# A change to a kernel

A Trainium2 kernel in raw Bass. Each change is traced through the code before it is run; then its result is given, and at the end why.

## The inputs

From the reference program:

~~~python
D_MODEL = 1024
BATCH = 1
SEQ = 256
DEPTH = 2
N_A_LAYERS = DEPTH // 2
N_B_LAYERS = DEPTH - N_A_LAYERS
N_DENSE = (DEPTH + 1) // 2
N_MOE = DEPTH // 2
HGRN_HEADS = 8
HGRN_HEAD_DIM = D_MODEL // HGRN_HEADS
HGRN_CHUNK = 64
NSA_HEADS = 16
NSA_KV_HEADS = 4
NSA_HPG = NSA_HEADS // NSA_KV_HEADS
NSA_HEAD_DIM = D_MODEL // NSA_HEADS
N_BRANCH = 3
CMP_BLOCK = 32
CMP_STRIDE = 16
CMP_HIDDEN = 256
SLC_BLOCK = 64
SLC_TOP = 16
WINDOW = 512
Q_BLOCK = 128
REL_BUCKETS = 32
REL_MAX_DIST = 2048
FFN_DIM = 2816
N_EXPERTS = 8
TOP_K = 2
EXPERT_DIM = 3584
NORM_EPS = 1e-6
NEG_INF = -1e30
FORCE_BONUS = 1e4
kernel_name = "hybrid_hgrn2_nsa_yoco_moe"
_drawn_inputs = setup_inputs
def setup_inputs(seed: int = 0) -> dict:
    key = jax.random.key(seed)
    ks = jax.random.split(key, 32)
    f32 = jnp.float32
    H, dh, G = NSA_HEADS, NSA_HEAD_DIM, NSA_KV_HEADS
    def nrm(k, shape, fan_in):
        return jax.random.normal(k, shape, f32) * fan_in ** -0.5
    def gain(k, shape):
        return 1.0 + 0.02 * jax.random.normal(k, shape, f32)
    return {
        'x': jax.random.normal(ks[0], (BATCH, SEQ, D_MODEL), f32),
        'norm_mix_g': gain(ks[1], (DEPTH, D_MODEL)),
        'norm_ffn_g': gain(ks[2], (DEPTH, D_MODEL)),
        'a_w_in': nrm(ks[3], (N_A_LAYERS, D_MODEL, 4 * D_MODEL), D_MODEL),
        'a_w_out': nrm(ks[4], (N_A_LAYERS, D_MODEL, D_MODEL), D_MODEL),
        'a_onorm_g': gain(ks[5], (N_A_LAYERS, HGRN_HEAD_DIM)),
        'lb_param': 0.1 * jax.random.normal(ks[6], (DEPTH, D_MODEL), f32),
        'kv_norm_g': gain(ks[7], (D_MODEL,)),
        'w_kv': nrm(ks[8], (D_MODEL, N_BRANCH * 2 * G * dh), D_MODEL),
        'k_norm_g': gain(ks[9], (N_BRANCH, dh)),
        'cmp_pos_k': 0.02 * jax.random.normal(ks[10], (CMP_BLOCK, dh), f32),
        'cmp_w1_k': nrm(ks[11], (CMP_BLOCK * dh, CMP_HIDDEN), CMP_BLOCK * dh),
        'cmp_w2_k': nrm(ks[12], (CMP_HIDDEN, dh), CMP_HIDDEN),
        'cmp_pos_v': 0.02 * jax.random.normal(ks[13], (CMP_BLOCK, dh), f32),
        'cmp_w1_v': nrm(ks[14], (CMP_BLOCK * dh, CMP_HIDDEN), CMP_BLOCK * dh),
        'cmp_w2_v': nrm(ks[15], (CMP_HIDDEN, dh), CMP_HIDDEN),
        'b_w_in': nrm(ks[16], (N_B_LAYERS, D_MODEL, H * dh + N_BRANCH * H), D_MODEL),
        'b_w_out': nrm(ks[17], (N_B_LAYERS, H * dh, D_MODEL), H * dh),
        'b_qnorm_g': gain(ks[18], (N_B_LAYERS, dh)),
        'rel_bias': 0.2 * jax.random.normal(ks[19], (REL_BUCKETS, H), f32),
        'ffn_w_gu': nrm(ks[20], (N_DENSE, D_MODEL, 2 * FFN_DIM), D_MODEL),
        'ffn_w_down': nrm(ks[21], (N_DENSE, FFN_DIM, D_MODEL), FFN_DIM),
        'moe_router': nrm(ks[22], (N_MOE, D_MODEL, N_EXPERTS), D_MODEL),
        'moe_w_gu': nrm(ks[23], (N_MOE, N_EXPERTS, D_MODEL, 2 * EXPERT_DIM), D_MODEL),
        'moe_w_down': nrm(ks[24], (N_MOE, N_EXPERTS, EXPERT_DIM, D_MODEL), EXPERT_DIM),
    }
def setup_inputs(seed=0):
    import zlib
    import numpy as np
    out = dict(_drawn_inputs(seed))
    spreads = {}
    factors = {'kv_norm_g': 5.87,
     'k_norm_g': 4.062,
     'cmp_pos_k': 22.76,
     'cmp_pos_v': 35.645,
     'b_qnorm_g': 3.703}
    for name, (base, spread) in spreads.items():
        noise = np.random.default_rng([zlib.crc32(name.encode()), seed]).standard_normal(out[name].shape)
        drawn = base * np.exp(spread * noise) if base else spread * noise
        out[name] = __import__('jax').numpy.asarray(drawn.astype(out[name].dtype))
    for name, factor in factors.items():
        out[name] = (out[name] * factor).astype(out[name].dtype)
    return out
~~~

## The kernel

This version passes the check below. Parts that the changes do not touch are left out, as marked.

~~~python
import math
from contextlib import ExitStack
import numpy as np
import concourse.bass as bass
from concourse import mybir
F32 = mybir.dt.float32
F32R = mybir.dt.float32r
I32 = mybir.dt.int32
U32 = mybir.dt.uint32
ALU = mybir.AluOpType
ACT = mybir.ActivationFunctionType
AX = mybir.AxisListType
P = 128
D = 1024
KC = D // P
T = 256
TT = T // P
BANKS = 8
RING, SLOT = 6, 2048
PAIRS = 3
HEADS_A = 8
CH = 32
NCH = T // CH
MID = CH // 2 - 1
FFN = 2816
FK = FFN // P
HB, G, HP, DH = 16, 4, 4, 64
CMP, STRIDE, HID = 32, 16, 256
NCMP = T // STRIDE - 1
BUCKETS, MAXDIST = 32, 2048
NEG = -1e30
E, ED = 8, 3584
# ... lines 33 to 69 left out
def layout(c):
    at, out = 0, {}
    for k, v in c.items():
        out[k] = (at, v.shape[1])
        at += v.shape[1]
    return out, at
def bias_tables():
    dist = T - 1 - np.arange(2 * T)
    win = np.zeros((BUCKETS + 1, 2 * T), np.float32)
    win[:BUCKETS] = (bucket(dist)[None, :] == np.arange(BUCKETS)[:, None]) & (dist >= 0)
    win[BUCKETS] = np.where(dist >= 0, 0.0, NEG)
    dist = (np.arange(T)[None, :] - STRIDE * np.arange(NCMP)[:, None] - (CMP - 1)).reshape(-1)
    cmp = np.zeros((BUCKETS + 1, NCMP * T), np.float32)
    cmp[:BUCKETS] = (bucket(dist)[None, :] == np.arange(BUCKETS)[:, None]) & (dist >= 0)
    cmp[BUCKETS] = np.where(dist >= 0, 0.0, NEG)
    return np.concatenate([win, cmp], axis=1)
ROW_MIX, ROW_FFN, ROW_KV, ROW_LB = 0, 2 * KC, 4 * KC, 5 * KC
ROW_O, ROW_Q, ROW_K, ROW_POS = 7 * KC, 7 * KC + 1, 7 * KC + 2, 7 * KC + 5
ROWS = ROW_POS + 2 * CMP * DH // P
def job_table():
    used, jobs, turn = [0] * BANKS, {}, [0]
    def job(name, bank=None, among=range(BANKS)):
        if bank is None:
            bank = among[turn[0] % len(among)]
            turn[0] += 1
        jobs[name] = (bank, used[bank])
        used[bank] += 1
# ... lines 97 to 106 stand in the diff
        for a in range(2):
            job(("KH", tt, a))
    for tt in range(TT):
        for a in range(2):
            job(("O", tt, a), a)
        for c in range(NCH // TT):
# ... lines 113 to 115 left out
    turn[0] = 0
# ... lines 117 to 120 left out
    job(("sum", 1))
# ... lines 122 to 125 left out
    for tt in range(TT):
# ... lines 127 to 129 left out
    turn[0] = 0
# ... lines 131 to 147 left out
    for tt in range(TT):
# ... lines 149 to 157 left out
    turn[0] = 0
# ... lines 159 to 208 left out
def trunk(nc, ins, out):
    J, JBASE, JTURN, JPER = job_table()
    HALVES, RAW, RAW_BASE, PAIR, PAIR_BASE = stream_table()
    CPOS, CWIDTH = layout(constants())
    ctx = ExitStack()
    with ctx:
        def sb(name, shape, dt=F32):
            return ctx.enter_context(nc.sbuf_tensor(name, shape, dt))
        def sem(name):
            return ctx.enter_context(nc.semaphore(name))
# ... lines 219 to 221 left out
        x_hi = sb("x_hi", [P, KC * T], F32R)
        x_lo = sb("x_lo", [P, KC * T], F32R)
# ... lines 224 to 226 left out
        hT = sb("hT", [P, KC, T])
        xn = sb("xn", [P, KC, T])
        const = sb("const", [P, CWIDTH])
        cols = sb("cols", [P, ROWS])
        rstd = sb("rstd", [P, T])
        eps = sb("eps", [P, 1])
        w_router = sb("w_router", [P, KC, E])
        w_gate = sb("w_gate", [P, KC, 3 * HB])
        w2 = sb("w2", [P, 2, 2, 2, DH])
        tb = sb("tb", [BUCKETS + 1, HB])
        AR = 15500
        arena = sb("arena", [P, AR])
        ps = ctx.enter_context(nc.psum_tensor("ps", [P, BANKS, 512], F32))
        scratch = nc.dram_tensor("bias_rows", (P, HB, T + P), F32, kind="Internal")
        def K(name):
            at, n = CPOS[name]
            return const[:, at:at + n]
        def area(at, *shape, parts=P):
            n = int(np.prod(shape))
            assert at + n <= AR, (at, n)
            v = arena[0:parts, at:at + n]
            if len(shape) == 1:
                return v
            letters = "abcd"[:len(shape)]
            return v.rearrange(f"p ({' '.join(letters)}) -> p {' '.join(letters)}",
# ... lines 252 to 257 stand in the diff
        QS, KE = area(8192, KC, T), area(10240, KC, T)
        VA = area(12288, TT, D)
        GA = silu_g
        AM = area(0, TT, HEADS_A, P)
        KH = area(2048, TT, HEADS_A, P)
        ST = xn[:, :, :].rearrange("p (s a) t -> p s (a t)", s=2).rearrange("p s (h e) -> p s h e", e=P)
        OA = KE
        OSQ, ORS = KM, QM
        dec = area(14336, KC * NCH)
        lbs = area(14336 + KC * NCH, 3, KC)
        HF = area(0, 2, 512)
        SG = area(1024, 2, 512)
        OH = area(2048, 2 * T + NCMP * T, parts=BUCKETS + 1)
        biasrow = area(6400, 2 * T, parts=HB)
        OT = xn
        QT = area(0, KC, T)
# ... lines 274 to 276 left out
        RC = area(7168, 2, CMP // 2, G * NCMP)
# ... lines 278 to 316 left out
        pick = area(10258, ITEMS, TURNS * E)
        prod = area(10642, ITEMS, TURNS * E)
        poscand = area(11026, TT, TURNS * E)
        route_f = area(11074, ITEMS)
        route = area(11090, 2 * ITEMS).bitcast(I32)
        lgT = area(11122, T, parts=E)
# ... lines 323 to 329 stand in the diff
        hi_ready = [sem(f"hi_ready{m}") for m in range(PAIRS)]
        lo_ready = [sem(f"lo_ready{m}") for m in range(PAIRS)]
        half_used, w1_used = sem("half_used"), sem("w1_used")
        x_hi_ready, x_lo_ready, hid_hi, hid_lo = sem("x_hi_ready"), sem("x_lo_ready"), sem("hid_hi"), sem("hid_lo")
        squared, rstd_ready, xn_ready = sem("squared"), sem("rstd_ready"), sem("xn_ready")
        act_step, dve_step, pool_step = sem("act_step"), sem("dve_step"), sem("pool_step")
        lb_diff, lb_ready, fgate_ready = sem("lb_diff"), sem("lb_ready"), sem("fgate_ready")
        logf_ready, k_ready, cum_ready = sem("logf_ready"), sem("k_ready"), sem("cum_ready")
        mid_ready, end_ready = sem("mid_ready"), sem("end_ready")
        exp_qm, exp_km, exp_qs, exp_ke, dec_ready = [sem(n) for n in ("exp_qm", "exp_km", "exp_qs", "exp_ke", "dec_ready")]
        km_ready, ke_ready, am_zero = sem("km_ready"), sem("ke_ready"), sem("am_zero")
        state_used = sem("state_used")
        osq_ready, ors_ready, oa_ready = sem("osq_ready"), sem("ors_ready"), sem("oa_ready")
        down_used = sem("down_used")
        rows_out, bias_in, p2_ready = sem("rows_out"), sem("bias_in"), sem("p2_ready")
        xkv_ready, shifted, keys_copied, rc_ready = sem("xkv_ready"), sem("shifted"), sem("keys_copied"), sem("rc_ready")
        gelu_ready, sq_b, rs_b, norm_b, gates_ready = [sem(n) for n in ("gelu_ready", "sq_b", "rs_b", "norm_b", "gates_ready")]
        pc_shift, pc_exp, pc_ready = sem("pc_shift"), sem("pc_exp"), sem("pc_ready")
        row_max, exp_done, weight_ready, p_ready, pv_done = [sem(n) for n in ("row_max", "exp_done", "weight_ready", "p_ready", "pv_done")]
        top_diff, top_sig, mask_ready = sem("top_diff"), sem("top_sig"), sem("mask_ready")
        counted, routed = sem("counted"), sem("routed")
        zeroed = sem("zeroed")
        cur_ready, sel_ready, xg_hi_ready, h_ready = [sem(n) for n in ("cur_ready", "sel_ready", "xg_hi_ready", "h_ready")]
        stored = sem("stored")
        def free_bank(eng, job):
            b, k = J[job]
            if k:
                eng.wait_ge(bank_free[b], k)
            return b
        def filled(eng, job):
            b, k = J[job]
            eng.wait_ge(bank_full[b], k + 1)
            return b
        def evacuated(eng, job):
            b, k = J[job]
            eng.wait_ge(bank_free[b], k + 1)
# ... lines 366 to 377 left out
        SPLIT = [n for n in HALVES if n in PAIR]
        PAIR_USER = {m: [n for n in SPLIT if PAIR[n][0] == m] for m in range(PAIRS)}
        def make_hi(eng, name):
            src = raw_arrived(eng, name)
            m, k = PAIR[name]
            if k:
                halves_used(eng, PAIR_USER[m][k - 1])
            eng.activation(w_hi[:, m, :], src, ACT.Copy).then_inc(hi_ready[m], 1)
        def make_lo(eng, name):
            m, k = PAIR[name]
            eng.wait_ge(hi_ready[m], k + 1)
            eng.tensor_tensor(w_lo[:, m, :], ring[:, RAW[name][0], :], w_hi[:, m, :].bitcast(F32), ALU.subtract).then_inc(lo_ready[m], 1)
# ... lines 390 to 406 left out
        for m, (kind, j, half) in enumerate(ITEM):
# ... lines 408 to 417 left out
        def item_hi(eng, m, i):
            item_arrived(eng, m, i)
            eng.activation(w_hi[:, m % PAIRS, :], ring[:, m % RING, :], ACT.Copy).then_inc(hi_ready[m % PAIRS], 1)
        def item_lo(eng, m, i):
            eng.wait_ge(hi_ready[m % PAIRS], pair_count(m, i) + 1)
            eng.tensor_tensor(w_lo[:, m % PAIRS, :], ring[:, m % RING, :], w_hi[:, m % PAIRS, :].bitcast(F32),
                              ALU.subtract).then_inc(lo_ready[m % PAIRS], 1)
        def item_refill_hi(eng, m, i):
            item_half_used(eng, m, i)
            n = m + PAIRS
            item_hi(eng, n % PER_ITEM, i + n // PER_ITEM)
        def item_refill_lo(eng, m, i):
            n = m + PAIRS
# ... lines 431 to 434 left out
        def state_read(eng, c):
            if (c + 1) % (NCH // TT) == 0:
                filled(eng, ("O", c // (NCH // TT), 1))
            else:
                eng.wait_ge(state_used, sum(x % (NCH // TT) != NCH // TT - 1 for x in range(1, c + 1)))
        CMP_AT = [2 + HB // 2 * tt for tt in range(TT)]
        units = [(tt, h) for tt in range(TT) for h in range(HB)]
        def pv_release(eng, u):
            if u % 8 == 7:
                filled(eng, ("OT", u // 8))
            else:
                eng.wait_ge(pv_done, u - u // 8 + 1)
# ... lines 447 to 453 stand in the diff
            which = {"q": 0, "f": 1, "i": 2, "g": 3}
            def columns(w, a, n=512):
                return w.rearrange("(k p) n -> p k n", p=P)[:, :, a:a + n]
            def slot_read(old):
                if old in PAIR:
                    sp.wait_ge(lo_ready[PAIR[old][0]], PAIR[old][1] + 1)
                elif old[1] % 2 == 0:
# ... lines 461 to 469 stand in the diff
                kind, c = name
                by_cols = ring[:, s, :].rearrange("p (k n) -> p k n", k=KC)
                by_rows = ring[:, s, :].rearrange("p (k n) -> p k n", k=2)
                if kind in which:
                    sp.dma_start(by_cols, columns(w_in, which[kind] * D + 256 * c, 256)).then_inc(slot_ready[s], 16)
                elif kind == "mixA":
                    sp.dma_start(by_cols, columns(w_out_a, 256 * c, 256)).then_inc(slot_ready[s], 16)
                elif kind in ("ga", "up"):
                    at = (FFN if kind == "up" else 0) + 256 * c
                    sp.dma_start(by_cols, columns(gu, at, 256)).then_inc(slot_ready[s], 16)
                elif kind == "dn":
                    sp.dma_start(by_rows, down[256 * c:256 * c + 256, :].rearrange("(k p) n -> p k n", p=P)).then_inc(slot_ready[s], 16)
                elif kind in ("kv0", "k", "v"):
                    at = 512 * c + (256 if kind == "v" else 0) if kind != "kv0" else 256 * c
                    sp.dma_start(by_cols, columns(kv, at, 256)).then_inc(slot_ready[s], 16)
                elif kind == "qB":
                    sp.dma_start(by_cols, columns(w_b, 256 * c, 256)).then_inc(slot_ready[s], 16)
                elif kind == "w1":
                    w1 = ins["cmp_w1_k" if c < 2 else "cmp_w1_v"].rearrange("(a k p) n -> a p k n", a=2, p=P)
                    sp.dma_start(by_cols, w1[c % 2]).then_inc(slot_ready[s], 16)
                else:
                    sp.dma_start(by_cols, columns(w_out_b, 256 * c, 256)).then_inc(slot_ready[s], 16)
            e_gu, e_down = ins["moe_w_gu"][0], ins["moe_w_down"][0]
            def load_item(i, e, slot_free):
                w_gu = e_gu[bass.ds(e, 1)].rearrange("o (k p) n -> p (o k) n", p=P)
                w_dn = e_down[bass.ds(e, 1)].rearrange("o (c k p) n -> p (o c) k n", p=P, k=2)
                for m, (kind, j, half) in enumerate(ITEM):
# ... lines 497 to 501 left out
                    else:
                        at = (ED if kind == "up" else 0) + 512 * j
                        sp.dma_start(ring[:, s, :].rearrange("p (k n) -> p k n", k=4),
                                     w_gu[:, 4 * half:4 * half + 4, at:at + 512]).then_inc(slot_ready[s], 16)
            def after_dense(m, i):
# ... lines 507 to 509 left out
                else:
                    sp.wait_ge(lo_ready[(m - RING) % PAIRS], pair_count(m - RING, 0) + 1)
            def after_item(m, i):
                n, i = (m - RING, i) if m >= RING else (m - RING + PER_ITEM, i - 1)
                sp.wait_ge(lo_ready[n % PAIRS], pair_count(n, i) + 1)
# ... lines 515 to 517 left out
            sp.wait_ge(routed, 1)
# ... lines 519 to 523 left out
            for m in range(PAIRS):
                after_item(m, n_items)
                sp.dma_start(ring[:, m, 0:16], e_gu[0, 0:P, 0:16]).then_inc(slot_ready[m], 16)
# ... lines 527 to 532 left out
        def _(pool):
            pool.memset(tb[BUCKETS:BUCKETS + 1, :], 1.0).then_inc(ones_row, 1)
            pool.wait_ge(ones_row, 1)
            for b in range(4):
# ... lines 537 to 539 left out
                pool.tensor_scalar(v, v, -1.0, 1.0, ALU.mult, ALU.add).then_inc(k_ready, 1)
            pool.wait_ge(k_ready, 4)
            for b in range(4):
                v = slice(2 * b, 2 * b + 2)
                pool.wait_ge(exp_km, b + 1)
                pool.tensor_tensor(KM[:, v, :], KM[:, v, :], FG[:, v, :], ALU.mult).then_inc(km_ready, 1)
                pool.wait_ge(exp_ke, b + 1)
                pool.tensor_tensor(KE[:, v, :], KE[:, v, :], FG[:, v, :], ALU.mult).then_inc(ke_ready, 1)
# ... lines 548 to 551 left out
            pool.dma_start(OH, ins["bias_onehot"]).then_inc(onehot_loaded, 16)
# ... lines 553 to 556 left out
            pool.dma_start(scratch.ap().rearrange("p h x -> h p x"),
                           biasrow[:, 0:row].unsqueeze(1).to_broadcast([HB, P, row])).then_inc(rows_out, 16)
            pool.wait_ge(rows_out, 16)
            pool.dma_start(BD, bass.AP(scratch, P - 1, [[HB * row - 1, P], [row, HB], [1, T]])).then_inc(bias_in, 16)
            for s in range(2):
                evacuated(pool, ("kv0", s))
                for par in range(2):
                    for gp in range(2):
                        dst = X2[DH * par:DH * par + DH, s, :, :].rearrange("p (j r) t -> p r j t", r=2)[:, gp, :, 0:T - par]
                        src = raw0[DH * gp:DH * gp + DH, 2 * s:2 * s + 2, par:T]
                        pool.dma_start(dst, src).then_inc(shifted, 16)
# ... lines 568 to 573 left out
            for u, (tt, h) in enumerate(units):
                pool.wait_ge(weight_ready, u + 1)
                v = LB[:, u % (LAG + 1), 1, 0:P * (tt + 1)]
                pool.tensor_scalar(v, v, RW[:, u, 1:2], None, ALU.mult).then_inc(p2_ready, 1)
# ... lines 578 to 581 left out
        def heads_out(act, n):
            k = filled(act, ("OT", n))
            tt, j = n // 2, n % 2
            act.activation(OT[:, 4 * j:4 * j + 4, P * tt:P * tt + P], ps[:, k, :].rearrange("p (c t) -> p c t", c=4),
                           ACT.Copy).then_inc(bank_free[k], 1)
        @block.scalar
        def _(act):
            steps = [0]
            def link(ins_):
# ... lines 591 to 616 stand in the diff
                for b in range(4):
                    evacuated(act, (sources, b))
                    act.activation(xn[:, 2 * b:2 * b + 2, :], hT[:, 2 * b:2 * b + 2, :], ACT.Square).then_inc(squared, 1)
                meanwhile()
                b = filled(act, ("sum", s))
                act.activation(rstd[:, :], ps[:, b, 0:T], ACT.Ln, bias=eps[:, :], scale=1.0 / D).then_inc(bank_free[b], 1)
                evacuated(act, ("sum", s))
                act.activation(rstd[:, :], rstd[:, :], ACT.Exp, scale=-0.5).then_inc(rstd_ready, 1)
            def x_hi_of(v):
# ... lines 626 to 639 stand in the diff
                               ACT.Sigmoid).then_inc(bank_free[k], 1)
                refill(make_hi, act, ("f", b))
            act.preload_act_table_set("natural_log_exp_and_others")
            for b in range(4):
                act.wait_ge(fgate_ready, 2 * b + 2)
                act.activation(QM[:, 2 * b:2 * b + 2, :], FG[:, 2 * b:2 * b + 2, :], ACT.Ln).then_inc(logf_ready, 1)
            for b in range(4):
                k = filled(act, ("i", b))
                act.activation(VA[:, :, 256 * b:256 * b + 256], ps[:, k, :].rearrange("p (a n) -> p a n", a=TT), ACT.Copy).then_inc(bank_free[k], 1)
                refill(make_hi, act, ("i", b))
                v = slice(2 * b, 2 * b + 2)
                act.wait_ge(cum_ready, 2 * b + 2)
                act.activation(QS[:, v, :], BC[:, v, :], ACT.Exp).then_inc(exp_qs, 1)
                act.wait_ge(mid_ready, b + 1)
                act.activation(KM[:, v, :], QM[:, v, :], ACT.Exp, scale=-1.0).then_inc(exp_km, 1)
                act.wait_ge(exp_km, b + 1)
                act.activation(QM[:, v, :], QM[:, v, :], ACT.Exp).then_inc(exp_qm, 1)
                act.wait_ge(end_ready, b + 1)
                act.activation(KE[:, v, :], KE[:, v, :], ACT.Exp).then_inc(exp_ke, 1)
            ends = BC.rearrange("p h (c w) -> p (h c) w", w=CH)[:, :, CH - 1:CH]
            act.activation(dec.rearrange("p (n o) -> p n o", o=1), ends, ACT.Exp).then_inc(dec_ready, 1)
# ... lines 661 to 670 left out
            for tt in range(TT):
                for a in range(2):
                    k = filled(act, ("KH", tt, a))
                    act.activation(KH[:, tt, 4 * a:4 * a + 4, :], ps[:, k, :].rearrange("p (h d) -> p h d", h=4),
                                   ACT.Copy).then_inc(bank_free[k], 1)
            for tt in range(TT):
                for a in range(2):
                    k = filled(act, ("O", tt, a))
                    src = ps[:, k, :].rearrange("p (h t) -> p h t", h=4)
                    act.activation(OSQ[:, 4 * a:4 * a + 4, P * tt:P * tt + P], src, ACT.Square).then_inc(osq_ready, 1)
                    act.activation(OA[:, 4 * a:4 * a + 4, P * tt:P * tt + P], src, ACT.Copy).then_inc(bank_free[k], 1)
            for b in range(4):
                k = filled(act, ("osum", b))
                act.activation(ORS[:, 2 * b:2 * b + 2, :], ps[:, k, :].rearrange("p (h t) -> p h t", h=2), ACT.Ln,
                               bias=eps[:, :], scale=1.0 / P).then_inc(bank_free[k], 1)
            for b in range(4):
                evacuated(act, ("osum", b))
                act.activation(ORS[:, 2 * b:2 * b + 2, :], ORS[:, 2 * b:2 * b + 2, :], ACT.Exp, scale=-0.5).then_inc(ors_ready, 1)
# ... lines 689 to 716 left out
            for br in (1, 2):
# ... lines 718 to 726 left out
                act.activation(ksq[br - 1], ps[:, k, :].rearrange("p (j t) -> p j t", j=2), ACT.Ln, bias=eps[:, :],
                               scale=1.0 / DH).then_inc(bank_free[k], 1)
# ... lines 729 to 739 left out
            for b in range(4):
                k = filled(act, ("qsum", b))
                act.activation(qsq[:, 2 * b:2 * b + 2, :], ps[:, k, :].rearrange("p (c t) -> p c t", c=2), ACT.Ln, bias=eps[:, :],
                               scale=1.0 / DH).then_inc(bank_free[k], 1)
# ... lines 744 to 802 left out
            act.activation(tw[:, :, 2:3], tw[:, :, 0:1], ACT.Sigmoid, scale=-1.0).then_inc(top_sig, 1)
            act.preload_act_table_set("silu_and_others")
            for n in range(4):
                k = filled(act, ("xtok", n))
                act.activation(xtok[:, n // 2, 512 * (n % 2):512 * (n % 2) + 512], ps[:, k, :], ACT.Copy).then_inc(bank_free[k], 1)
            def gathered_hi(n):
                act.activation(xg_hi[:, 4 * n:4 * n + 4, :], ps[:, 6 + n, :].rearrange("p (c t) -> p c t", c=4), ACT.Copy).then_inc(xg_hi_ready, 1)
# ... lines 810 to 812 left out
            for n in range(4):
                k = filled(act, ("htok", n))
                act.activation(acc[:, n // 2, 512 * (n % 2):512 * (n % 2) + 512], ps[:, k, :], ACT.Copy).then_inc(bank_free[k], 1)
            act.wait_ge(counted, 1)
            n_items = act.value_load(route[0:1, ITEMS:ITEMS + 1], min_val=E, max_val=ITEMS - 1)
            with act.Fori(0, n_items) as i:
                def hidden_hi(j):
# ... lines 820 to 823 left out
                    act.activation(hid[:, j % 2, 0, :], ps[:, b, :], ACT.Copy).then_inc(hid_hi, 1)
                for m, (kind, j, half) in enumerate(ITEM):
                    if m == PER_ITEM - 1:
                        b, k = bank_count(("y", 1), i)
                        act.wait_ge(bank_full[b], k + 1)
                        act.activation(yt[:, 512:D], ps[:, b, :], ACT.Copy).then_inc(bank_free[b], 1)
# ... lines 830 to 843 left out
                        gathered_hi(half)
        @block.vector
        def _(dve):
            steps = [0]
            def link(ins_):
                steps[0] += 1
# ... lines 850 to 864 stand in the diff
            def x_lo_of(v):
# ... lines 866 to 877 stand in the diff
                            dve.scalar_tensor_tensor(xn[:, c, :], hT[:, c, :], cols[:, gain + c:gain + c + 1], rstd[:, :],
# ... lines 879 to 890 stand in the diff
                evacuated(dve, ("f", h // 2))
                dve.tensor_scalar(FG[:, h, :], FG[:, h, :], lbs[:, 2, h:h + 1], lbs[:, 1, h:h + 1], ALU.mult, ALU.add).then_inc(fgate_ready, 1)
                if h % 2 == 1:
                    refill(make_lo, dve, ("f", h // 2))
            mids = BC.rearrange("p h (c w) -> p (h c) w", w=CH)
# ... lines 896 to 898 left out
            for b in range(4):
                dve.wait_ge(logf_ready, b + 1)
                for h in (2 * b, 2 * b + 1):
                    dve.tensor_tensor_scan(BC[:, h, :], K("restart"), QM[:, h, :], 0.0, ALU.mult, ALU.add).then_inc(cum_ready, 1)
# ... lines 903 to 906 left out
                refill(make_lo, dve, ("i", b))
            for b in range(4):
                refill(make_lo, dve, ("g", b))
            for b in range(4):
# ... lines 911 to 914 left out
                src = ps[:, k, :].rearrange("p (h t) -> p h t", h=2)
                link(dve.tensor_tensor(QM[:, v, :], QM[:, v, :], src, ALU.mult))
                dve.tensor_tensor(QS[:, v, :], QS[:, v, :], src, ALU.mult).then_inc(bank_free[k], 1)
# ... lines 918 to 1006 left out
            for s in range(2):
                dve.wait_ge(shifted, 16 * 4 * (s + 1) if s == 1 else 16 * 8)
                for g in range(G):
                    src = X2[:, s, g, :]
                    src = bass.AP(src.tensor, src.offset, [src.ap[0], [2, CMP // 2], [STRIDE, NCMP]])
                    at = ROW_POS + s * CMP // 2
# ... lines 1013 to 1159 left out
            with dve.Fori(0, n_items) as i:
# ... lines 1161 to 1165 left out
                def hidden_lo(j):
                    b, k = bank_count(("hT", j), i)
                    dve.wait_ge(hid_hi, FFN // 256 + i * NPAIR + j + 1)
                    dve.tensor_tensor(hid[:, j % 2, 1, :], ps[:, b, :], hid[:, j % 2, 0, :].bitcast(F32), ALU.subtract).then_inc(bank_free[b], 1)
                for m, (kind, j, half) in enumerate(ITEM):
# ... lines 1171 to 1177 left out
                    if kind == "up" and half == 1:
# ... lines 1179 to 1184 left out
                        dve.tensor_tensor(HM[:, j % 2, :], SU[:, j % 2, :], ps[:, b, :], ALU.mult).then_inc(bank_free[b], 1)
# ... lines 1186 to 1203 left out
                        dve.wait_ge(xg_hi_ready, 2 * i + half + 3)
                        gathered_lo(half)
            for n in range(4):
                added(n, n_items)
        @block.tensor
        def _(pe):
# ... lines 1210 to 1232 stand in the diff
                mm(o, w[0], x[0], start, False, **kw)
                mm(o, w[0], x[1], False, False, **kw)
                return mm(o, w[1], x[0], False, stop, **kw)
            def parts(pair, f):
                return [f(v) for v in pair]
            def x_part(c, tokens=slice(0, T)):
                return [v[:, T * c + tokens.start:T * c + tokens.stop] for v in (x_hi, x_lo)]
            x_pieces = [0]
            def project(name, wait_x):
                slot, k = PAIR[name]
                b = free_bank(pe, name)
                def sweep(weights, part, first, final):
                    for m in range(2):
                        for c in range(KC):
                            if wait_x and m == 0 and c % 2 == 0 and weights is w_hi:
                                pe.wait_ge(x_lo_ready if part else x_hi_ready, x_pieces[0] + c // 2 + 1)
                            last = mm(ps[:, b, T * m:T * m + T], weights[:, slot, 256 * c + P * m:256 * c + P * m + P], x_part(c)[part],
                                      first and m == 0 and c == 0, final and m == 1 and c == KC - 1, skip_group_check=True)
                    return last
                pe.wait_ge(hi_ready[slot], k + 1)
                sweep(w_hi, 0, True, False)
                sweep(w_hi, 1, False, False)
                pe.wait_ge(lo_ready[slot], k + 1)
                sweep(w_lo, 0, False, True).then_inc(bank_full[b], 1)
                if wait_x:
                    x_pieces[0] += 4
            def project_tokens(name):
                pair = pair_ready(pe, name)
                b = free_bank(pe, name)
                for tt in range(TT):
                    for c in range(KC):
                        w = [v[:, 256 * c:256 * c + 256] for v in pair]
                        last = split_product(ps[:, b, 256 * tt:256 * tt + 256], x_part(c, slice(P * tt, P * tt + P)), w, c == 0, c == KC - 1)
                last.then_inc(bank_full[b], 1)
# ... lines 1267 to 1274 stand in the diff
                for b in range(4):
                    project((name, b), False)
            for b in range(4):
                evacuated(pe, ("q", b))
            pe.wait_ge(km_ready, 4)
            pe.wait_ge(ke_ready, 4)
            for tt in range(TT):
                for a in range(2):
                    b = free_bank(pe, ("A", tt, a))
# ... lines 1284 to 1287 left out
                for a in range(2):
                    b = free_bank(pe, ("KH", tt, a))
                    for n in range(4):
                        last = pe.transpose(ps[:, b, P * n:P * n + P], KE[:, 4 * a + n, P * tt:P * tt + P], ident)
# ... lines 1292 to 1295 left out
            for tt in range(TT):
# ... lines 1297 to 1303 left out
                for c in range(per):
# ... lines 1305 to 1313 left out
                    if gc >= 1:
                        for a in range(2):
                            evacuated(pe, ("U", gc - 1, a))
                        for h in range(HEADS_A):
                            b = banks[h // 4]
                            at = P * (h % 4) + CH * c
# ... lines 1320 to 1358 left out
            for tt in range(TT):
                b = free_bank(pe, ("biasc", tt))
                for n in range(NCMP):
                    at = 2 * T + n * T + P * tt
# ... lines 1363 to 1434 left out
            def turned(u):
# ... lines 1436 to 1439 left out
                for br in range(2):
                    for s in range(tt + 1):
                        at = P * ((tt + 1) * br + s)
                        last = pe.transpose(ps[:, b, at:at + P], LB[:, u % (LAG + 1), br, P * s:P * s + P], ident)
                last.then_inc(bank_full[b], 1)
            def values(u):
# ... lines 1446 to 1453 left out
                at = P * (h // 2 % 4)
                o = ps[half, b, at:at + P]
                mm(o, VC[:, DH * g:DH * g + DH], PCT[:, n % 2, P * hp:P * hp + P], True, False)
                for br in range(2):
                    for s in range(tt + 1):
                        at = P * ((tt + 1) * br + s)
# ... lines 1460 to 1475 left out
                if s > LAG:
                    values(s - LAG - 1)
            for n in range(4):
                evacuated(pe, ("OT", n))
            dense("mixB")
# ... lines 1481 to 1487 stand in the diff
            b = free_bank(pe, ("router",))
            for tt in range(TT):
                last = pe.transpose(ps[:, b, E * tt:E * tt + E], lgT[:, P * tt:P * tt + P], ident[0:E, 0:E])
            last.then_inc(bank_full[b], 1)
            def to_tokens(name, src):
                for n in range(4):
                    b = free_bank(pe, (name, n))
                    for c in range(4):
                        last = pe.transpose(ps[:, b, P * c:P * c + P], src[:, 4 * (n % 2) + c, P * (n // 2):P * (n // 2) + P], ident)
                    last.then_inc(bank_full[b], 1)
            pe.wait_ge(mask_ready, 1)
            b = free_bank(pe, ("rank",))
# ... lines 1500 to 1520 left out
            with pe.Fori(0, n_items) as i:
# ... lines 1522 to 1528 left out
                def high(m):
                    pe.wait_ge(hi_ready[m % PAIRS], pair_count(m, i) + 1)
                    return w_hi[:, m % PAIRS, :]
                def low(m):
                    pe.wait_ge(lo_ready[m % PAIRS], pair_count(m, i) + 1)
# ... lines 1534 to 1545 left out
                for m, (kind, j, half) in enumerate(ITEM):
                    if kind == "dn":
# ... lines 1548 to 1553 left out
                        for c in (2 * half, 2 * half + 1):
                            for part in range(2):
                                for n in range(2):
                                    b = JTURN[("y", n)][0]
                                    at = D * (c % 2) + 512 * n
# ... lines 1559 to 1561 left out
                        for c in (2 * half, 2 * half + 1):
                            for n in range(2):
                                b = JTURN[("y", n)][0]
                                at = D * (c % 2) + 512 * n
# ... lines 1566 to 1608 left out
def kernel(**inputs):
# ... lines 1610 to 1614 left out
    arrays, ins = {}, {}
# ... lines 1616 to 1618 left out
    for name, a in given.items():
        arrays[f"in_{name}"] = a
        ins[name] = nc.dram_tensor(f"in_{name}", a.shape, _mybir.dt.from_np(a.dtype), kind="ExternalInput").ap()
# ... lines 1622 to 1625 left out
~~~

## The check

Each version is built for the chip and then run in the instruction-level simulator with its race detector on. The run must end, and the outputs must be finite and agree with the reference within bounds. A version can fail by a data race, a semaphore race, a deadlock, NaN or inf, wrong values, a read of memory that it has not written, or a refusal by the build. The simulator fills memory that was never written with NaN and refuses most reads of bytes that still belong to an earlier tile.

## Change 1, to the kernel above

~~~diff
--- before.py
+++ after.py
@@ -97,10 +97,11 @@
     for b in range(4):
         job(("xT", b))
     job(("rows", 0))
-    job(("sum", 0))
     for name in ("f", "i", "g", "q"):
         for b in range(4):
             job((name, b))
+            if (name, b) == ("f", 0):
+                job(("rows", 1))
     for tt in range(TT):
         for a in range(2):
             job(("A", tt, a))
@@ -252,6 +253,9 @@
                                **{x: s for x, s in zip(letters[1:], shape[1:])})
         x_in = area(0, TT, D)
         rows = area(2048, P)
+        x_sq = area(2176, D)
+        x_unit = area(3200, TT, D)
+        x_ssq, x_rstd = area(5248, TT), area(5250, TT)
         FG = area(0, KC, T)
         BC = area(2048, KC, T)
         QM, KM = area(4096, KC, T), area(6144, KC, T)
@@ -323,7 +327,9 @@
         bank_full = [sem(f"bank_full{b}") for b in range(BANKS)]
         bank_free = [sem(f"bank_free{b}") for b in range(BANKS)]
         slot_ready = [sem(f"slot_ready{s}") for s in range(RING)]
-        x_loaded, const_loaded = sem("x_loaded"), sem("const_loaded")
+        x_loaded, const_loaded = [sem(f"x_loaded{tt}") for tt in range(TT)], sem("const_loaded")
+        gains_loaded, ident_loaded, x_rstd_ready, x_unit_ready = sem("gains_loaded"), sem("ident_loaded"), sem("x_rstd_ready"), sem("x_unit_ready")
+        unit_turned = sem("unit_turned")
         rows_loaded, small_loaded = sem("rows_loaded"), sem("small_loaded")
         onehot_loaded, ones_row = sem("onehot_loaded"), sem("ones_row")
         eps_set = sem("eps_set")
@@ -447,7 +453,8 @@
         block = ctx.enter_context(nc.Block())
         @block.sync
         def _(sp):
-            sp.dma_start(x_in, ins["x"][0].rearrange("(a p) d -> p a d", p=P)).then_inc(x_loaded, 16)
+            for tt in range(TT):
+                sp.dma_start(x_in[:, tt, :], ins["x"][0, P * tt:P * tt + P, :]).then_inc(x_loaded[tt], 16)
             w_in, w_out_a = ins["a_w_in"][0], ins["a_w_out"][0]
             gu, down = ins["ffn_w_gu"][0], ins["ffn_w_down"][0]
             kv, w_b, w_out_b = ins["w_kv"], ins["b_w_in"][0], ins["b_w_out"][0]
@@ -461,9 +468,30 @@
                     sp.wait_ge(w1_used, old[1] // 2 + 1)
                 else:
                     filled(sp, ("hid", old[1] // 2))
-            sp.wait_ge(rows_loaded, 16 * 11)
+            def small_loads():
+                def row_load(at, src):
+                    sp.dma_start(rows[at:at + src.shape[0], 0:src.shape[1]], src).then_inc(rows_loaded, 16)
+                sp.dma_start(const[:, 2 * P:CWIDTH], ins["tables"][:, 2 * P:CWIDTH]).then_inc(const_loaded, 16)
+                row_load(ROW_FFN, ins["norm_ffn_g"].rearrange("l (k p) -> (l k) p", p=P))
+                row_load(ROW_KV, ins["kv_norm_g"].rearrange("(k p) -> k p", p=P))
+                row_load(ROW_LB, ins["lb_param"].rearrange("l (k p) -> (l k) p", p=P))
+                row_load(ROW_O, ins["a_onorm_g"])
+                for half in range(2):
+                    for at, src in ((ROW_Q, ins["b_qnorm_g"]), (ROW_K, ins["k_norm_g"])):
+                        n = src.shape[0]
+                        sp.dma_start(rows[at:at + n, DH * half:DH * half + DH], src).then_inc(rows_loaded, 16)
+                row_load(ROW_POS, ins["cmp_pos_k"].rearrange("(a b) d -> a (b d)", b=2))
+                row_load(ROW_POS + CMP // 2, ins["cmp_pos_v"].rearrange("(a b) d -> a (b d)", b=2))
+                sp.dma_start(w_router[:, :, :], ins["moe_router"][0].rearrange("(k p) e -> p k e", p=P)).then_inc(small_loaded, 16)
+                sp.dma_start(w_gate[:, :, :], ins["b_w_in"][0].rearrange("(k p) n -> p k n", p=P)[:, :, D:D + 3 * HB]).then_inc(small_loaded, 16)
+                for s, n in enumerate(("cmp_w2_k", "cmp_w2_v")):
+                    for twice in range(2):
+                        sp.dma_start(w2[:, s, :, twice, :], ins[n].rearrange("(k p) d -> p k d", p=P)).then_inc(small_loaded, 16)
+                sp.dma_start(tb[0:BUCKETS, :], ins["rel_bias"]).then_inc(small_loaded, 16)
             for n, name in enumerate(HALVES):
                 s, _k = RAW[name]
+                if n == PAIRS:
+                    small_loads()
                 if n >= RING:
                     old = HALVES[n - RING]
                     slot_read(old)
@@ -591,26 +619,8 @@
                 steps[0] += 1
                 ins_.then_inc(act_step, 1)
                 act.wait_ge(act_step, steps[0])
-            def row_load(at, src):
-                act.dma_start(rows[at:at + src.shape[0], 0:src.shape[1]], src).then_inc(rows_loaded, 16)
-            act.dma_start(const[:, :], ins["tables"]).then_inc(const_loaded, 16)
-            row_load(ROW_MIX, ins["norm_mix_g"].rearrange("l (k p) -> (l k) p", p=P))
-            row_load(ROW_FFN, ins["norm_ffn_g"].rearrange("l (k p) -> (l k) p", p=P))
-            row_load(ROW_KV, ins["kv_norm_g"].rearrange("(k p) -> k p", p=P))
-            row_load(ROW_LB, ins["lb_param"].rearrange("l (k p) -> (l k) p", p=P))
-            row_load(ROW_O, ins["a_onorm_g"])
-            for half in range(2):
-                for at, src in ((ROW_Q, ins["b_qnorm_g"]), (ROW_K, ins["k_norm_g"])):
-                    n = src.shape[0]
-                    act.dma_start(rows[at:at + n, DH * half:DH * half + DH], src).then_inc(rows_loaded, 16)
-            row_load(ROW_POS, ins["cmp_pos_k"].rearrange("(a b) d -> a (b d)", b=2))
-            row_load(ROW_POS + CMP // 2, ins["cmp_pos_v"].rearrange("(a b) d -> a (b d)", b=2))
-            act.dma_start(w_router[:, :, :], ins["moe_router"][0].rearrange("(k p) e -> p k e", p=P)).then_inc(small_loaded, 16)
-            act.dma_start(w_gate[:, :, :], ins["b_w_in"][0].rearrange("(k p) n -> p k n", p=P)[:, :, D:D + 3 * HB]).then_inc(small_loaded, 16)
-            for s, n in enumerate(("cmp_w2_k", "cmp_w2_v")):
-                for twice in range(2):
-                    act.dma_start(w2[:, s, :, twice, :], ins[n].rearrange("(k p) d -> p k d", p=P)).then_inc(small_loaded, 16)
-            act.dma_start(tb[0:BUCKETS, :], ins["rel_bias"]).then_inc(small_loaded, 16)
+            act.dma_start(const[:, 0:2 * P], ins["tables"][:, 0:2 * P]).then_inc(ident_loaded, 16)
+            act.dma_start(rows[ROW_MIX:ROW_MIX + 2 * KC, :], ins["norm_mix_g"].rearrange("l (k p) -> (l k) p", p=P)).then_inc(gains_loaded, 16)
             act.preload_act_table_set("natural_log_exp_and_others")
             act.wait_ge(eps_set, 1)
             def norm_stats(s, sources, meanwhile=lambda: None):
@@ -626,14 +636,25 @@
                 act.activation(x_hi[:, v[0]], v[1], ACT.Copy).then_inc(x_hi_ready, 1)
             def norm_hi(s):
                 for b in range(4):
-                    act.wait_ge(xn_ready, KC * s + 2 * b + 2)
+                    act.wait_ge(xn_ready, KC * (s - 1) + 2 * b + 2)
                     x_hi_of((slice(512 * b, 512 * b + 512), xn[:, 2 * b:2 * b + 2, :].rearrange("p c t -> p (c t)")))
-            norm_stats(0, "xT", lambda: make_hi(act, SPLIT[0]))
-            norm_hi(0)
+            for tt in range(TT):
+                act.wait_ge(x_loaded[tt], 16)
+                link(act.activation(x_sq, x_in[:, tt, :], ACT.Square, accum_out=x_ssq[:, tt:tt + 1]))
+                link(act.activation(x_rstd[:, tt:tt + 1], x_ssq[:, tt:tt + 1], ACT.Ln, bias=eps[:, :], scale=1.0 / D))
+                act.activation(x_rstd[:, tt:tt + 1], x_rstd[:, tt:tt + 1], ACT.Exp, scale=-0.5).then_inc(x_rstd_ready, 1)
+            make_hi(act, SPLIT[0])
+            evacuated(act, ("rows", 0))
+            for c in range(KC):
+                act.wait_ge(unit_turned, c // 2 + 1)
+                last = act.activation(x_hi[:, T * c:T * c + T], ps[:, 4 + c // 2, T * (c % 2):T * (c % 2) + T], ACT.Copy,
+                                      scale=cols[:, ROW_MIX + c:ROW_MIX + c + 1])
+                if c % 2 == 1:
+                    last.then_inc(x_hi_ready, 1)
+            for name in SPLIT[1:PAIRS]:
+                make_hi(act, name)
             act.wait_ge(lb_diff, 1)
             act.activation(lbs[:, 1, :], lbs[:, 0, :], ACT.Sigmoid).then_inc(lb_ready, 1)
-            for name in SPLIT[1:PAIRS]:
-                make_hi(act, name)
             for b in range(4):
                 k = filled(act, ("f", b))
                 act.activation(FG[:, 2 * b:2 * b + 2, :], ps[:, k, :].rearrange("p (h t) -> p h t", h=2),
@@ -850,15 +871,27 @@
                 ins_.then_inc(dve_step, 1)
                 dve.wait_ge(dve_step, steps[0])
             dve.memset(eps[:, :], EPS).then_inc(eps_set, 1)
-            for b in range(4):
-                k = filled(dve, ("xT", b))
-                dve.tensor_copy(hT[:, 2 * b:2 * b + 2, :], ps[:, k, :].rearrange("p (c t) -> p c t", c=2)).then_inc(bank_free[k], 1)
+            def residual_in(tt):
+                for n in range(2):
+                    k = filled(dve, ("xT", 2 * tt + n))
+                    dve.tensor_copy(hT[:, 4 * n:4 * n + 4, P * tt:P * tt + P],
+                                    ps[:, k, :].rearrange("p (c t) -> p c t", c=4)).then_inc(bank_free[k], 1)
             k = filled(dve, ("rows", 0))
-            dve.tensor_copy(cols[:, :], ps[:, k, 0:ROWS]).then_inc(bank_free[k], 1)
-            evacuated(dve, ("rows", 0))
-            dve.tensor_sub(lbs[:, 0, :], cols[:, ROW_LB:ROW_LB + KC], cols[:, ROW_LB + KC:ROW_LB + 2 * KC]).then_inc(lb_diff, 1)
+            dve.tensor_copy(cols[:, 0:2 * KC], ps[:, k, 0:2 * KC]).then_inc(bank_free[k], 1)
+            residual_in(0)
+            for tt in range(TT):
+                dve.wait_ge(x_rstd_ready, tt + 1)
+                dve.tensor_scalar(x_unit[:, tt, :], x_in[:, tt, :], x_rstd[:, tt:tt + 1], None, ALU.mult).then_inc(x_unit_ready, 1)
+            residual_in(1)
+            for c in range(KC):
+                dve.wait_ge(x_hi_ready, c // 2 + 1)
+                last = dve.scalar_tensor_tensor(x_lo[:, T * c:T * c + T], ps[:, 4 + c // 2, T * (c % 2):T * (c % 2) + T],
+                                                cols[:, ROW_MIX + c:ROW_MIX + c + 1], x_hi[:, T * c:T * c + T].bitcast(F32),
+                                                ALU.mult, ALU.subtract)
+                if c % 2 == 1:
+                    last.then_inc(x_lo_ready, 1)
             def normalise(s, dst, gain, ready):
-                dve.wait_ge(rstd_ready, s + 1)
+                dve.wait_ge(rstd_ready, s)
                 for c in range(KC):
                     dve.scalar_tensor_tensor(dst[:, c, :], hT[:, c, :], cols[:, gain + c:gain + c + 1], rstd[:, :],
                                              ALU.mult, ALU.mult).then_inc(ready, 1)
@@ -866,12 +899,12 @@
                 x_pieces[0] += 1
                 dve.wait_ge(x_hi_ready, x_pieces[0])
                 dve.tensor_tensor(x_lo[:, v[0]], v[1], x_hi[:, v[0]].bitcast(F32), ALU.subtract).then_inc(x_lo_ready, 1)
-            x_pieces = [0]
+            x_pieces = [4]
             def input_lo(x):
                 for b in range(4):
                     x_lo_of((slice(512 * b, 512 * b + 512), x[:, 2 * b:2 * b + 2, :].rearrange("p c t -> p (c t)")))
             def normalise_input(s, gain):
-                dve.wait_ge(rstd_ready, s + 1)
+                dve.wait_ge(rstd_ready, s)
                 for b in range(5):
                     if b < 4:
                         for c in (2 * b, 2 * b + 1):
@@ -879,12 +912,12 @@
                                                      ALU.mult, ALU.mult).then_inc(xn_ready, 1)
                     if b >= 1:
                         x_lo_of((slice(512 * b - 512, 512 * b), xn[:, 2 * b - 2:2 * b, :].rearrange("p c t -> p (c t)")))
-            make_lo(dve, SPLIT[0])
-            for b in range(4):
-                evacuated(dve, ("xT", b))
-            normalise_input(0, ROW_MIX)
-            for name in SPLIT[1:PAIRS]:
+            for name in SPLIT[0:PAIRS]:
                 make_lo(dve, name)
+            k = filled(dve, ("rows", 1))
+            dve.tensor_copy(cols[:, 2 * KC:ROWS], ps[:, k, 2 * KC:ROWS]).then_inc(bank_free[k], 1)
+            evacuated(dve, ("rows", 1))
+            dve.tensor_sub(lbs[:, 0, :], cols[:, ROW_LB:ROW_LB + KC], cols[:, ROW_LB + KC:ROW_LB + 2 * KC]).then_inc(lb_diff, 1)
             dve.wait_ge(lb_ready, 1)
             link(dve.tensor_scalar(lbs[:, 2, :], lbs[:, 1, :], -1.0, 1.0, ALU.mult, ALU.add))
             for h in range(HEADS_A):
@@ -1210,23 +1243,31 @@
             ident, ones, halves = K("ident"), K("ones"), K("halves")
             def mm(o, w, x, start, stop, **kw):
                 return pe.matmul(o, w, x, start=start, stop=stop, **kw)
-            pe.wait_ge(const_loaded, 16)
-            pe.wait_ge(x_loaded, 16)
-            for n in range(4):
-                b = free_bank(pe, ("xT", n))
-                for c in range(2):
-                    for tt in range(TT):
-                        last = pe.transpose(ps[:, b, T * c + P * tt:T * c + P * tt + P],
-                                            x_in[:, tt, P * (2 * n + c):P * (2 * n + c) + P], ident)
-                last.then_inc(bank_full[b], 1)
-            pe.wait_ge(rows_loaded, 16 * 11)
+            pe.wait_ge(ident_loaded, 16)
+            pe.wait_ge(gains_loaded, 16)
             b = free_bank(pe, ("rows", 0))
-            pe.transpose(ps[:, b, 0:ROWS], rows[0:ROWS, :], ident[0:ROWS, 0:ROWS]).then_inc(bank_full[b], 1)
+            pe.transpose(ps[:, b, 0:2 * KC], rows[0:2 * KC, :], ident[0:2 * KC, 0:2 * KC]).then_inc(bank_full[b], 1)
+            for tt in range(TT):
+                pe.wait_ge(x_loaded[tt], 16)
+                for n in range(2):
+                    b = free_bank(pe, ("xT", 2 * tt + n))
+                    for c in range(4):
+                        last = pe.transpose(ps[:, b, P * c:P * c + P], x_in[:, tt, P * (4 * n + c):P * (4 * n + c) + P], ident)
+                    last.then_inc(bank_full[b], 1)
+            evacuated(pe, ("rows", 0))
+            for tt in range(TT):
+                pe.wait_ge(x_unit_ready, tt + 1)
+                for n in range(4):
+                    for c in range(2):
+                        last = pe.transpose(ps[:, 4 + n, T * c + P * tt:T * c + P * tt + P],
+                                            x_unit[:, tt, P * (2 * n + c):P * (2 * n + c) + P], ident)
+                    if tt == TT - 1:
+                        last.then_inc(unit_turned, 1)
             def norm_sum(s):
                 b = free_bank(pe, ("sum", s))
                 for c in range(KC):
                     if c % 2 == 0:
-                        pe.wait_ge(squared, 4 * s + c // 2 + 1)
+                        pe.wait_ge(squared, 4 * (s - 1) + c // 2 + 1)
                     last = mm(ps[:, b, 0:T], ones, xn[:, c, :], c == 0, c == KC - 1)
                 last.then_inc(bank_full[b], 1)
             def split_product(o, w, x, start, stop, **kw):
@@ -1267,8 +1308,13 @@
             def dense(name):
                 for b in range(4):
                     project((name, b), b == 0)
-            norm_sum(0)
-            dense("f")
+            project(("f", 0), True)
+            pe.wait_ge(rows_loaded, 16 * 10)
+            pe.wait_ge(const_loaded, 16)
+            b = free_bank(pe, ("rows", 1))
+            pe.transpose(ps[:, b, 0:ROWS], rows[0:ROWS, :], ident[0:ROWS, 0:ROWS]).then_inc(bank_full[b], 1)
+            for b in range(1, 4):
+                project(("f", b), False)
             for b in range(4):
                 project_tokens(("i", b))
             for name in ("g", "q"):
@@ -1481,7 +1527,7 @@
             norm_sum(3)
             b = free_bank(pe, ("logits",))
             for k in range(KC):
-                pe.wait_ge(xn_ready, 4 * KC + k + 1)
+                pe.wait_ge(xn_ready, 3 * KC + k + 1)
                 last = mm(ps[0:E, b, 0:T], w_router[:, k, :], xn[:, k, :], k == 0, k == KC - 1)
             last.then_inc(bank_full[b], 1)
             evacuated(pe, ("logits",))
~~~

### Trace

1. Hunks in order.
- job_table: drops ("sum",0) and adds ("rows",1) after ("f",0).
- Areas: x_sq 2176..3199, x_unit 3200..5247, x_ssq 5248..5249, x_rstd 5250..5251.
- Semaphores: x_loaded becomes two; gains_loaded, ident_loaded, x_rstd_ready, x_unit_ready and unit_turned are new.
- sync: x arrives in two DMAs; `small_loads` carries the small DMAs at n == PAIRS.
- scalar: keeps only the ident/ones and mix-gain loads; statistics come from `accum_out`; x_hi is made straight from ps banks 4..7.
- vector: `residual_in`, x_unit, x_lo from ps banks 4..7, cols in two pieces, wait constants shifted by one norm.
- tensor: rows 0 shortened, new transposes into banks 4..7, `project(("f", 0), True)`, rows 1, then f1..f3. The squared and xn_ready counts shift.

2. Banks. `among[turn[0] % len(among)]` is run by hand from turn 0. xT0..3 take banks 0, 1, 2, 3. rows0 takes 4, f0 takes 5, rows1 takes 6, f1 takes 7, f2 takes 0, f3 takes 1, i0 takes 2, i1 3, i2 4, i3 5. Before the change sum0 held 5 and f0 held 6, so f1 and later jobs keep their places. f0, bank 5, has use index 0.

3. Loads of x. Each `x_loaded[tt]` receives one DMA of 16, and ACT and PE wait for 16. DVE reads x_in only after `x_rstd_ready`, which ACT raises after reading the same half. Both halves are covered.

4. Row counts. `small_loads` issues FFN, KV, LB, O (4), two halves times two sources (4), and two positions (2), which is 10. PE waits `16 * 10`. Mix gains use gains_loaded, waited on earlier by PE. The first transpose reads rows 0..15, and the later DMAs start at ROW_FFN = 16, so those bytes are disjoint. The count holds.

5. Does any early reader of const miss its data? ident is read after ident_loaded; the DMA covers columns 0 to 255. The constants layout is left out, so the place of ident and ones is unprinted. "restart" is read by DVE after rows 1 was evacuated, and PE waited on const_loaded before that transpose. Nothing printed contradicts this.

6. Statistics on ACT. For tt=0: Square writes x_sq and x_ssq[0] and is linked; Ln reads x_ssq[0] and is linked; Exp reads x_rstd[0] and raises x_rstd_ready to 1. The read in the following instruction is therefore guarded by a wait each time, which answers the same-engine read-after-write warning in the Trainium skill's VectorE page. For tt=1 the x_sq rewrite follows the earlier link. DVE then multiplies by x_rstd after the wait. Clean.

7. SBUF overlap. x_unit 3200..5247 meets BC (2048..4095) and QM (4096..6143). QM is written after fgate_ready, BC after logf_ready, and both follow f0, which follows the PE transposes of x_unit. FG (0..2047) is first written after `filled(act, ("f", 0))`, later than every read of x_in. rows at 2048..2175 is read by the rows1 transpose; BC's first scan by DVE comes after DVE's own rows1 wait. These reuses are ordered.

8. Unit transposes. PE does `evacuated(pe, ("rows", 0))`, so bank_free[4] >= 1, then fills bank 4+n. For tt=0 four banks get columns 0:128 and 256:384; for tt=1 the other columns. unit_turned reaches 1 after bank 4, 2 after bank 5, 3 after bank 6, 4 after bank 7. ACT for c=0 and c=1 waits for 1 and reads bank 4; c=2 and c=3 wait for 2 and read bank 5; c=7 waits for 4 and reads bank 7. DVE waits x_hi_ready 1 before bank 4, 2 before bank 5, 4 before bank 7, so ACT has left each bank before DVE enters it. Does the scale operand cols exist? ACT waits `evacuated(act, ("rows", 0))`; DVE wrote it itself, several waited instructions earlier, and x_hi_ready is later still. The producers and these two readers agree.

9. Who releases banks 4..7 after those readers? They are not jobs: neither ACT's nor DVE's reads increment bank_free. The next writer of bank 5 is f0. `free_bank(pe, ("f", 0))` returns b=5, k=0, and `if k:` skips the wait. PE then waits `hi_ready[slot] >= 1`, raised by `make_hi(act, SPLIT[0])` if f0 is SPLIT[0] (stream_table is left out). That sits before ACT's x_hi loop in program order, so it orders nothing about bank 5's reads.

10. Could the x waits inside `sweep` do it? First trip: m=0, c=0, part 0 waits `x_hi_ready >= x_pieces[0] + 0 + 1 = 1`. That value is raised by ACT's c=1 instruction, which read bank 4. PE then issues the matmul with start into `ps[:, 5, 0:256]`. ACT's c=2 still has to read `ps[:, 4 + 1, 0:256]`, the same bytes, and raises x_hi_ready to 2 only after c=3. DVE's c=2 waits for that 2 before reading the same bytes. At c=2 PE does wait for x_hi_ready 2, but matmuls c=0 and c=1 have already been let go. x_lo_ready is first waited in the second sweep, after all sixteen matmuls of the first.

11. So the PE write and the ACT read of bank 5 columns 0:256 have no order between them, and neither have the PE write and DVE's later read. The Trainium skill's PSUM page says TensorE write against ScalarE or VectorE read in one bank and quadrant is a collision the chip does not arbitrate. The contents would also be a partial product instead of the transposed unit rows. The chain x_hi_ready=1 frees bank 4 for ACT's part only, never bank 5. The m=1 matmuls start after x_hi_ready 4, but DVE may still be reading bank 5 columns 256:512.

12. Remaining banks. rows1 writes bank 6 after the f0 sweeps; the w_hi sweep on part 1 waited x_lo_ready up to 4, so both readers had left bank 6. f1 on bank 7 is likewise behind. Bank 4 is next written by i2, far later. Only bank 5 is exposed.

13. Deadlock check. PE's rows1 needs sync's small loads, issued after only three ring loads, without any slot wait. ACT waits lb_diff after its three make_hi; DVE reaches lb_diff after three make_lo and rows1. PE reaches rows1 after f0, which needs just hi/lo of its slot. No cycle is seen.

14. Counts. DVE's x_pieces starts at 4, and PE's grows to 4 after f0. `rstd_ready >= s` and `squared` at 4*(s-1) match three remaining norms. The logits' 3*KC drops one KC from 4*KC. These agree.

15. Weighing: one fault stands, f0's first accumulation landing in bank 5 while the unit rows there still await ACT and DVE. No wait closes it on any schedule, and it precedes every output comparison. Wrong values would follow from the same overwrite, but the race detector should meet the unordered accesses first. The forecast is a data race on PSUM bank 5.

Verdict before the run: it fails with a data race (chance of passing: 4 in 100).

### Result

The version failed with a data race.

~~~text
PsumBankConflict: PSUM bank conflict (core 0): PE WRITE(ps) and the earlier Activation READ(ps) both use PSUM bank 5, partitions 0-31, and nothing orders them: the earlier instruction is Activation instruction #13 and engine PE is only synchronized with Activation instructions through #11.
Prior Instruction I-1096 : ACT Activation wait:S[unit_turned]>=2 out=[dt.float32r@x_hi_set+768:[[2048, 128], [1, 256]]] in=[dt.float32@ps_set+2816:[[4096, 128], [1, 256]], 0, dt.float32@cols_set+3:[[93, 128], [1, 1]], 0] func=ActivationFunctionType.Copy  update:S[x_hi_ready]++1
Current Instruction I-3677 :  PE Matmult wait:S[x_hi_ready]>=1 out=[dt.float32@ps_set+2560:[[4096, 128], [1, 256]]] in=[dt.float32r@x_hi_set:[[2048, 128], [1, 256]], dt.float32r@w_hi_set:[[6144, 128], [1, 128]]] start_tensor_calc=True stop_tensor_calc=False tile_size=(128, 128) tile_position=(0, 0) 
~~~

## Trying a fix

Step 10 found it. The PE write at `ps_set+2560`, released by `x_hi_ready` >= 1, starts f0 in bank 5. Activation #13 is c=3, reading `ps_set+2816` there; PE knows only #11. A repair that leaves f0 and the unit rows in bank 5 must supply both readers' release of it.

~~~diff
--- before.py
+++ after.py
@@ -1309,4 +1309,5 @@
                 for b in range(4):
                     project((name, b), b == 0)
+            pe.wait_ge(x_lo_ready, 2)
             project(("f", 0), True)
             pe.wait_ge(rows_loaded, 16 * 10)
~~~

DVE raises `x_lo_ready` to 2 after its c=3 read of bank 5, and it reached that bank only after ACT's `x_hi_ready` 2. One wait therefore covers both readers. Its producers need only unit transposes that PE has already issued, so no cycle arises and no count moves. Banks 6 and 7 are next written after the waits for `x_lo_ready` 4 inside f0. The remaining risk is a later fault, or one in left-out lines such as the constants layout. Chance of passing: 89 in 100.

The patched version passed the check.

The pass confirms that one wait clears bank 5, with no hidden fault in this check; the patched version was not run on a chip. It cures the fault and gives up overlap of f0's first matmuls with the first two x pieces. The text before this run is false where it says "need only unit transposes": `x_lo_ready` 2 also needs the x halves, rows 0, `residual_in` and ACT's first `make_hi`, whose PE work is already issued.

## Why change 1 failed

A bank filled outside the job table needs some wait, its own or one already there, that orders the next writer after its last readers. The unit rows in `ps[:, 4 + n, ...]` raise no `bank_free`, and f0 has use index 0, so `free_bank` skips its wait. Before the change banks 5 and 6 held nothing ahead of the sum and f0, and the xT banks were released as jobs.

The message names bank 5, partitions 0-31, although the write and the reported read use different columns. The Trainium skill's PSUM page agrees: a TensorE write at the same time as a ScalarE or VectorE access in one bank and quadrant raises an error and can give bad data. The matmul could also overwrite transposed rows before they are read. Results on a chip would be exposed to the same fault (not run).

The trace in hindsight. The forecast was right, by the true cause. Steps 9 and 10 decided it. Step 10 followed c=2 on columns 0:256; the message reports the next read, on columns 256:512 of the same bank, and both reads are unordered.

Step 13 is false where it says f0 "needs just hi/lo of its slot": `project(("f", 0), True)` also waits `x_hi_ready` and `x_lo_ready` up to 4. ACT and DVE raise these before they need rows1, so no cycle results, and the patched version's earlier wait for `x_lo_ready` 2 adds none. The bank numbers of step 2 and the counts of steps 4 and 14 recount correctly. Step 9 left open whether f0 is SPLIT[0], and step 5 left the place of ident and ones open, since those lines are left out.

To carry over. When a change writes PSUM banks by fixed number beside a bank allocator, list the next job in each of those banks and find the wait that covers the last reader. A value of a progress semaphore covers only the reads that are ordered before the increment to that value.
